# A change to a kernel

A Trainium2 kernel in Tile for eight cores. Each change is traced through the code before it is run; then its result is given, and at the end why.

## The inputs

From the reference program:

~~~python
D_MODEL = 1024
BATCH = 1
SEQ = 256
DEPTH = 2
HEAD_DIM = 64
ROPE_THETA = 10000.0
NORM_EPS = 1e-6
QUERY_BLOCK = 128
A_Q_HEADS = 8
A_KV_HEADS = 2
A_WINDOW = 128
B_HEADS = 8
C_HEADS = 8
C_PATTERNS = ((128, 1), (512, 4), (2048, 16))
D_HEADS = 8
MOBA_BLOCK = 256
MOBA_TOPK = 3
MOBA_Q_CHUNK = 16
PEER_HEADS = 8
PEER_N_KEYS = 128
PEER_N_EXPERTS = PEER_N_KEYS * PEER_N_KEYS
PEER_TOPK = 16
PEER_D_KEY = 256
PEER_TOKEN_CHUNK = 128
N_EVEN = (DEPTH + 1) // 2
N_ODD = DEPTH // 2
AB_IN = (A_Q_HEADS + 2 * A_KV_HEADS + 3 * B_HEADS) * HEAD_DIM
AB_OUT = (A_Q_HEADS + B_HEADS) * HEAD_DIM
CD_IN = 3 * (C_HEADS + D_HEADS) * HEAD_DIM
CD_OUT = (C_HEADS + D_HEADS) * HEAD_DIM
kernel_name = 'hybrid_swa_stick_dilated_moba_peer'
_drawn_inputs = setup_float32
def setup_float32(seed: int = 0) -> dict:
    key = jax.random.key(0)
    ks = jax.random.split(key, 21)
    D = D_MODEL
    def nrm(k, shape, scale):
        return jax.random.normal(k, shape, jnp.float32) * scale
    return {
        'x': nrm(ks[0], (BATCH, SEQ, D), 1.0),
        'c': nrm(ks[1], (BATCH, D), 1.0),
        'ada_w': nrm(ks[2], (DEPTH, D, 6 * D), 0.5 * D ** -0.5),
        'ada_b': nrm(ks[3], (DEPTH, 6 * D), 0.02),
        'norm_mix_g': 1.0 + nrm(ks[4], (DEPTH, D), 0.02),
        'norm_ffn_g': 1.0 + nrm(ks[5], (DEPTH, D), 0.02),
        'w_in_ab': nrm(ks[6], (N_EVEN, D, AB_IN), D ** -0.5),
        'w_out_ab': nrm(ks[7], (N_EVEN, AB_OUT, D), AB_OUT ** -0.5),
        'sinks_a': nrm(ks[8], (N_EVEN, A_Q_HEADS), 1.0),
        'qnorm_a': 1.0 + nrm(ks[9], (N_EVEN, HEAD_DIM), 0.02),
        'knorm_a': 1.0 + nrm(ks[10], (N_EVEN, HEAD_DIM), 0.02),
        'w_in_cd': nrm(ks[11], (N_ODD, D, CD_IN), D ** -0.5),
        'w_out_cd': nrm(ks[12], (N_ODD, CD_OUT, D), CD_OUT ** -0.5),
        'qnorm_c': 1.0 + nrm(ks[13], (N_ODD, HEAD_DIM), 0.02),
        'knorm_c': 1.0 + nrm(ks[14], (N_ODD, HEAD_DIM), 0.02),
        'qnorm_d': 1.0 + nrm(ks[15], (N_ODD, HEAD_DIM), 0.02),
        'knorm_d': 1.0 + nrm(ks[16], (N_ODD, HEAD_DIM), 0.02),
        'peer_wq': nrm(ks[17], (DEPTH, D, PEER_HEADS * PEER_D_KEY), D ** -0.5),
        'peer_subkeys': nrm(ks[18], (DEPTH, 2, PEER_N_KEYS, PEER_D_KEY // 2), (PEER_D_KEY // 2) ** -0.5),
        'peer_u': nrm(ks[19], (DEPTH, PEER_N_EXPERTS, D), D ** -0.5),
        'peer_v': nrm(ks[20], (DEPTH, PEER_N_EXPERTS, D), 1.0),
    }
def setup_float32(seed=0):
    import zlib
    import numpy as np
    out = dict(_drawn_inputs(seed))
    spreads = {}
    factors = {'norm_mix_g': 2.89,
     'sinks_a': 4.446,
     'qnorm_a': 6.495,
     'knorm_a': 5.92,
     'qnorm_c': 8.0,
     'knorm_c': 8.0,
     'qnorm_d': 8.0,
     'knorm_d': 8.0}
    for name, (base, spread) in spreads.items():
        noise = np.random.default_rng([zlib.crc32(name.encode()), seed]).standard_normal(out[name].shape)
        drawn = base * np.exp(spread * noise) if base else spread * noise
        out[name] = jnp.asarray(drawn.astype(out[name].dtype))
    for name, factor in factors.items():
        out[name] = (out[name] * factor).astype(out[name].dtype)
    return out
def setup_inputs():
    return {k: jnp.asarray(v).astype(jnp.bfloat16) for k, v in setup_float32(0).items()}
~~~

## The kernel

This version passes the check below. Parts that the changes do not touch are left out, as marked.

~~~python
import ml_dtypes
import numpy as np
import concourse.bass as bass
from concourse import mybir
F32 = mybir.dt.float32
BF = mybir.dt.bfloat16
I32 = mybir.dt.int32
ACT = mybir.ActivationFunctionType
ALU = mybir.AluOpType
AX = mybir.AxisListType
NPBF = ml_dtypes.bfloat16
GROUPS = [list(range(8))]
NEG = -1.0e9
EPS = 1e-6
# ... lines 15 to 25 left out
def _consts():
# ... lines 27 to 36 left out
    ma = lay(np.where((d >= 0) & (d <= 127), 0.0, NEG), 0.0)
# ... lines 38 to 46 left out
    cb = np.concatenate(
        [np.eye(128), np.ones((128, 128)), ma, mch.astype(np.float64), mcl, md, ms,
# ... lines 49 to 64 left out
def kernel(tc, ins, outs):
# ... lines 66 to 75 left out
    with ExitStack() as es:
        cst = es.enter_context(tc.tile_pool(name="cst", bufs=1))
        wts = es.enter_context(tc.tile_pool(name="wts", bufs=1))
        work = es.enter_context(tc.tile_pool(name="work", bufs=1))
        psp = es.enter_context(tc.tile_pool(name="psp", bufs=1, space=bass.MemoryType.PSUM))
# ... lines 81 to 85 left out
        def ps(dt=F32, n=512):
            return psp.tile([128, n], dt, name="mm", tag="mm", bufs=3)
        def pa(dt=F32, n=512):
            return psp.tile([128, n], dt, name="pa", tag="pa", bufs=3)
        def va():
            return psp.tile([128, 512], F32, name="va", tag="va", bufs=2)
        def wt(shape, dt, name, bufs=1, tag=None):
            return work.tile(shape, dt, name=name, tag=tag or name, bufs=bufs)
        big = []
        def bulk(out, in_):
            ins_ = dma(out=out, in_=in_)
            if len(big) >= 3:
                tc.add_manual_dep(ins_.ins, big[-3].ins.name,
                                  mybir.DependencyInfo(mybir.DependencyClass.Sync, mybir.DependencyReason.DATA),
                                  reason="few bulk loads in flight")
            big.append(ins_)
# ... lines 102 to 110 left out
        cond_i = cst.tile([128, 8], BF, name="cond_i")
        dma(out=cond_i[:], in_=ins["c"].rearrange("o (p k) -> (o p) k", p=128))
        ada = [None, None]
        asrc = [ins["ada_w"][l].rearrange("(p k) n -> p k n", p=128) for l in range(2)]
# ... lines 115 to 117 left out
        def load_ada1(h):
            a = wts.tile([128, 4, 768], BF, name="ada1", tag="ada1", bufs=1)
            for k in range(0, 4, 2):
                bulk(a[:, k : k + 2, :], asrc[1][:, 4 * h + k : 4 * h + k + 2, :])
            return a
        ident_t = cst.tile([128, 128], BF, name="ident")
        dma(out=ident_t[:], in_=ca_d[:])
        ident = ident_t[:]
        prm = cst.tile([48, 128], BF, name="prm")
        for i, nm in enumerate(("norm_mix_g", "norm_ffn_g")):
            dma(out=prm[16 * i : 16 * i + 16, :], in_=ins[nm].rearrange("l (r p) -> (l r) p", p=128))
        dma(out=prm[32:44, :], in_=ins["ada_b"].rearrange("l (b p) -> (l b) p", p=128))
        xn = work.tile([128, 2, 1024], BF, name="xn", tag="oall", bufs=2)
        dma(out=xn[:], in_=ins["x"].rearrange("o (i t) d -> t (o i) d", t=128))
        cf = cst.tile([128, cfn.shape[1]], F32, name="cf")
# ... lines 133 to 137 left out
        sel = cst.tile([128, 8], F32, name="sel")
        dma(out=sel[:], in_=e8_d[bass.ds(pid, 1), :].to_broadcast([128, 8]))
        win = [None, None]
        def load_win(l):
            win[l] = wts.tile([128, 8, 6, 64], BF, name="win", tag="win", bufs=1)
            if l == 0:
                w = ins["w_in_ab"][0]
                offs = [pid * 64, 768 + pid * 64, 512 + (pid // 4) * 64, 1280 + pid * 64,
                        640 + (pid // 4) * 64, 1792 + pid * 64]
            else:
                w = ins["w_in_cd"][0]
# ... lines 149 to 154 left out
        gq = cst.tile([128, 6, 64], BF, name="gq")
        for i, nm in enumerate(("qnorm_a", "knorm_a", "qnorm_c", "knorm_c", "qnorm_d", "knorm_d")):
            dma(out=gq[:, i, :], in_=ins[nm][0:1, :].to_broadcast([128, 64]))
        xo = cst.tile([128, 2, 128], BF, name="xo")
        dma(out=xo[:], in_=ins["x"].rearrange("o (i t) d -> t (o i) d", t=128)[:, :, bass.ds(pid * 128, 128)])
        cb = cst.tile([128, cbn.shape[1] - 256], BF, name="cb")
# ... lines 161 to 165 left out
        m_a, m_ch, m_cl, m_d, m_s, _ = take(386), take(386), take(386), take(386), take(384), take(128)
        iota8 = take(1024).rearrange("p (i t) -> p i t", t=8)
        sink = cst.tile([128, 1], BF, name="sink")
        with nc.allow_non_contiguous_dma(reason="one sink value"):
            dma(out=sink[:], in_=ins["sinks_a"][0:1, bass.ds(pid, 1)].to_broadcast([128, 1]))
        wout = [None, None]
        wq = [None, None]
        sk = cst.tile([128, 4, 128], BF, name="sk")
        def load_wout(l):
            wout[l] = wts.tile([128, 8, 128], BF, name="wout", tag="wout", bufs=1)
            w = ins["w_out_ab" if l == 0 else "w_out_cd"][0]
# ... lines 177 to 179 left out
        def load_wq(l):
            wq[l] = wts.tile([128, 8, 256], BF, name="wq", tag="wq", bufs=1)
            s = ins["peer_wq"][l].rearrange("(k p) n -> p k n", p=128)
            for k in range(0, 8, 4):
                bulk(wq[l][:, k : k + 4], s[:, k : k + 4])
        ci = cst.tile([128, 256], I32, name="ci")
        usrc = [ins["peer_u"][l].rearrange("(i e) d -> e i d", e=128) for l in range(2)]
        vsrc = [ins["peer_v"][l].rearrange("(i e) d -> e i d", e=128) for l in range(2)]
        V = {}
        UT = [None, None]
        def load_u(l):
            UT[l] = wts.tile([128, 16, 8, 128], BF, name="UT", tag="UT", bufs=1)
            for i in range(16):
                bulk(UT[l][:, i].rearrange("p k e -> p (k e)"), usrc[l][:, i, :])
        def load_v(l, h):
# ... lines 195 to 207 stand in the diff
        mean1 = cst.tile([128, 1], F32, name="mean1")
        dve.memset(mean1[:], 1.0 / 1024)
        ones2 = cst.tile([2, 128], F32, name="ones2")
        dve.memset(ones2[:], 1.0)
        cond = cst.tile([128, 8], F32, name="cond")
        dve.tensor_scalar(cond[:], cond_i[:], -80.0, None, ALU.max)
        act.activation(cond[:], cond[:], ACT.Exp, scale=-1.0)
        dve.tensor_scalar_add(cond[:], cond[:], 1.0)
        dve.reciprocal(cond[:], cond[:])
        dve.tensor_mul(cond[:], cond[:], cond_i[:])
        condb = cst.tile([128, 8, 2], BF, name="condb")
        dve.tensor_copy(condb[:, :, 0], cond[:])
        dve.tensor_sub(condb[:, :, 1], cond[:], condb[:, :, 0])
# ... lines 221 to 227 stand in the diff
        def mods_part(p, a, k0):
            for k in range(a.shape[1]):
                for b in range(6):
                    last = pe.matmul(p[:, 2 * b : 2 * b + 2], a[:, k, 128 * b : 128 * b + 128], condb[:, k0 + k, :],
                                     start=(k == 0 and b == 0), stop=(k == a.shape[1] - 1), skip_group_check=True)
            return last
        def mods(l, p, first=None):
            if l == 0:
                pt = ps(BF, 1024)
                pe.transpose(pt[:, 0:44], prm[0:44, :], ident[0:44, 0:44])
                dve.tensor_copy(prmT[:, 0:44], pt[:, 0:44])
            m = cst.tile([128, 6], F32, name=f"mods{l}")
            dve.reduce_sum(m[:], p[:, 0:12].rearrange("p (j a) -> p j a", a=2), axis=AX.X)
            if first is not None:
                dve.tensor_add(m[:], m[:], first[:])
            dve.tensor_add(m[:], m[:], prmT[:, 32 + 6 * l : 38 + 6 * l])
            ma = cst.tile([128, 8, 6], F32, name=f"mall{l}")
            allgather(ma[:], m[:], "R p f -> S p R f", "m")
            mvl = cst.tile([128, 6, 8], F32, name=f"mv{l}")
            dve.tensor_copy(mvl[:], ma[:].rearrange("p r f -> p (r f)").rearrange("p (j r) -> p j r", j=6))
            for i, j in enumerate((1, 4)):
                g = prmT[:, 16 * i + 8 * l : 16 * i + 8 * l + 8]
                dve.scalar_tensor_tensor(mvl[:, j], mvl[:, j], 1.0, g, ALU.add, ALU.mult)
            mv.append(mvl)
        def own_mods(l):
            mvl = mv[l]
            tmp = cst.tile([128, 6, 8], F32, name=f"mt{l}")
            dve.tensor_mul(tmp[:], mvl[:], sel[:].unsqueeze(1).to_broadcast([128, 6, 8]))
            ow = cst.tile([128, 6], F32, name=f"own{l}")
            dve.reduce_sum(ow[:], tmp[:], axis=AX.X)
            own.append(ow)
        p = ps()
        mods_part(p, ada0, 0)
        mods(0, p)
# ... lines 262 to 264 left out
        ssx = cst.tile([128, 2], F32, name="ssx")
        for t in range(2):
            act.activation(xbuf[:, 2048 + 1024 * t : 3072 + 1024 * t], xn[:, t], ACT.Square, scale=1.0 / 32, accum_out=ssx[:, t : t + 1])
            rsqrt(ssx[:, t : t + 1], ssx[:, t : t + 1])
            dve.tensor_scalar_mul(xr2[:, t], xn[:, t], ssx[:, t : t + 1])
        for t in range(2):
            for r4 in range(2):
                p = pa()
                for r in range(4):
                    c0 = (4 * r4 + r) * 128
                    pe.transpose(p[:, 128 * r : 128 * r + 128], xr2[:, t, c0 : c0 + 128], identf)
                (act.copy if r4 % 2 else dve.tensor_copy)(xrT[:, 4 * r4 : 4 * r4 + 4, 128 * t : 128 * t + 128],
                                                          p[:].rearrange("p (r t) -> p r t", r=4))
        xin = []
        for t in range(2):
            xa = wt([128, 8, 264], BF, f"xa{t}")
            h32 = work.tile([128, 8, 128], F32, name="h32", tag="oa", bufs=2)
            xv = xrT[:, :, 128 * t : 128 * t + 128]
            for r in range(8):
                dve.tensor_scalar(h32[:, r], xv[:, r], mv[0][:, 1, r : r + 1], mv[0][:, 0, r : r + 1], ALU.mult, ALU.add)
                if r % 4 == 3:
                    act.copy(xa[:, r - 3 : r + 1, 0:128], h32[:, r - 3 : r + 1])
                    dve.tensor_sub(xa[:, r - 3 : r + 1, 128:256], h32[:, r - 3 : r + 1], xa[:, r - 3 : r + 1, 0:128])
            xin.append(xa)
        vpads = []
        for dt in (F32, BF):
            vp = cst.tile([128, 2, 2, 128], dt, name=f"vpad{len(vpads)}")
            pool.memset(vp[:], 0.0)
# ... lines 293 to 312 stand in the diff
        dma(out=ci[:], in_=ci_d[:, 0:256])
        load_u(0)
        ada1 = load_ada1(0)
# ... lines 316 to 334 stand in the diff
            dve.tensor_copy(s2[:, :, 0], mv[l][:, j])
            dve.tensor_sub(s2[:, :, 1], mv[l][:, j], s2[:, :, 0])
            return s2
        def bias_in(l):
            s2 = shift_parts(l, 0, f"shm{l}")
            p = ps()
            for k in range(8):
                pe.matmul(p[0:2, 0:384], s2[:, k, :], win[l][:, k].rearrange("p j n -> p (j n)"), start=(k == 0), stop=(k == 7))
            r2 = cst.tile([2, 384], F32, name="binr")
            act.copy(r2[:], p[0:2, 0:384])
            p = ps()
            pe.matmul(p[:, 0:384], ones2[:], r2[:], start=True, stop=True)
            b = cst.tile([128, 384], F32, name=f"bin{l}")
            act.copy(b[:], p[:, 0:384])
            return b
        def bias_query(l):
            s2 = shift_parts(l, 3, f"shf{l}")
            p = ps()
            for i in range(2):
                for k in range(8):
                    pe.matmul(p[:, 2 * i : 2 * i + 2], wq[l][:, k, 128 * i : 128 * i + 128], s2[:, k, :],
                              start=(k == 0), stop=(k == 7))
            qb = cst.tile([128, 2], F32, name=f"qb{l}")
            dve.reduce_sum(qb[:], p[:, 0:4].rearrange("p (i a) -> p i a", a=2), axis=AX.X)
            p = ps()
            for i in range(2):
                qbb = wt([128, 128], F32, "qbb", 2)
                dve.tensor_copy(qbb[:], qb[:, i : i + 1].to_broadcast([128, 128]))
                pe.matmul(p[:, 128 * i : 128 * i + 128], qbb[:], skT[:, 2 * l + i], start=True, stop=True)
            b = cst.tile([128, 256], F32, name=f"bq{l}")
            act.copy(b[:], p[:, 0:256])
            return b
        def softmax_scores(l, t, qT, kT, masks):
            n = 128 * (t + 1)
            nk = n + 1 - l
            s = pa()
            pe.matmul(s[:, 0:n], qT, kT[:, 0:n], start=True, stop=False, skip_group_check=True)
            for i, m in enumerate(masks):
                pe.matmul(s[:, 0:nk], ident, m[:, 129 * t : 129 * t + nk], start=False, stop=(i == len(masks) - 1), skip_group_check=True)
            return s
        def softmax_probs(l, t, g, s, dt):
            idn = identf if dt == F32 else ident
            n = 128 * (t + 1)
            nk = n + 1 - l
# ... lines 379 to 387 stand in the diff
            dve.tensor_scalar_mul(pb[:, 0:n], pf[:, 0:n], l_[:])
            for j in range(t + 1):
                pe.transpose(p[:, 128 * j : 128 * j + 128], pb[:, 128 * j : 128 * j + 128], idn)
            (act.copy if g else dve.tensor_copy)(pT[:, 0:n], p[:, 0:n])
            return pT
        def stick_scores(t, qT, kT):
            z = pa()
            n = 128 * (t + 1)
            for j in range(t + 1):
                pe.matmul(z[:, 128 * j : 128 * j + 128], kT[:, 128 * j : 128 * j + 128], qT, start=(j == 0), stop=False, skip_group_check=True)
            pe.matmul(z[:, 0:n], ident, m_s[:, 128 * t : 128 * t + n], start=False, stop=True, skip_group_check=True)
            return z
        def stick_probs(t, z):
# ... lines 401 to 407 stand in the diff
            dve.tensor_add(zr[:, 0:n], e[:, 0:n], zr[:, 0:n])
# ... lines 409 to 424 stand in the diff
            for a in range(2):
                nn = 384 if l == 0 or a == 0 else 256
                for k in range(8):
                    last_in[l, t] = pe.matmul(p[:, 0:nn], xa[:, k, 128 * a : 128 * a + 128], w[:, k, 0:nn],
                                              start=(k == 0 and a == 0), stop=(k == 7 and a == 1), skip_group_check=True)
            vdst = vpad[:, t].rearrange("p g n -> p (g n)").rearrange("p (a n) -> p a n", n=64)[:, 0:4:3, :]
            if l == 0:
                pv = p[:, 0:256].rearrange("p (q g n) -> p q g n", q=2, g=2)
                act.mul(qkb[:, 0, 1], pv[:, 0, 1], 0.125)
                act.copy(qkb[:, 1, 1], pv[:, 1, 1])
                xq = pv[:, :, 0:1]
            else:
                xqt = wt([128, 256], F32, "xqt", 2)
                dve.scalar_tensor_tensor(xqt[:], p[:, 0:256], rstd[:], bias[:, 0:256], ALU.mult, ALU.add)
                xq = xqt[:].rearrange("p (q g n) -> p q g n", q=2, g=2)
            sq = wt([128, 2, H, 64], F32, f"xsq{l}", 2, "xsq")
            act.activation(sq[:], xq, ACT.Square, scale=0.125)
            ss = wt([128, 2 * H], F32, f"ss{l}", 2)
            dve.reduce_sum(ss[:], sq[:].rearrange("p q g n -> p (q g) n"), axis=AX.X)
            rsqrt(ss[:], ss[:])
            xs = wt([128, 2, H, 64], F32, f"xs{l}", 2, "xs")
            dve.tensor_mul(xs[:], xq, ss[:].rearrange("p (q g) -> p q g", q=2).unsqueeze(3).to_broadcast([128, 2, H, 64]))
            tb = wt([128, 2, H, 64], F32, f"tb{l}", 2, "tb")
            dve.tensor_mul(tb[:, :, :, 0:32], xs[:, :, :, 32:64], rs[l][:, t, :, :, 0:32])
            dve.tensor_mul(tb[:, :, :, 32:64], xs[:, :, :, 0:32], rs[l][:, t, :, :, 32:64])
            ta = wt([128, 2, H, 64], F32, f"ta{l}", 2, "xsq")
            dve.tensor_mul(ta[:], xs[:], rc[l][:, t])
            dve.tensor_add(qkb[:, :, 0:H], ta[:], tb[:])
            if l == 0:
                act.copy(vdst, p[:, 256:384].rearrange("p (g n) -> p g n", g=2))
# ... lines 455 to 462 stand in the diff
                    kTs[l, g] = wt([64, 256], F32, f"kT{g}")
                q = wt([64, 128], F32, f"qT{g}", 2)
                (dve.tensor_copy if g == 0 else act.copy)(q[:], p[0:64, 0:128])
                (act.copy if g == 0 else dve.tensor_copy)(kTs[l, g][:, 128 * t : 128 * t + 128], p[0:64, 128:256])
# ... lines 467 to 480 stand in the diff
                    last_pv[l, t] = pe.matmul(p[:, 0:128], vpad[:, j, g], P[:, 128 * j : 128 * j + 128],
                                              start=(g == 0 and j == 0), stop=(g == 1 and j == t), skip_group_check=True)
            n = 2 if l == 0 else 1
            oT = wt([128, n, 128], BF, f"oT{l}{t}")
            act.copy(oT[:, 0], p[:, 0:128])
            if l == 0:
# ... lines 487 to 493 stand in the diff
            for r in range(8):
                for a in range(n):
# ... lines 496 to 502 stand in the diff
            pay = wt([128, 264], BF, f"pay{t}", 2)
            act.activation(pay[:, 0:128], xn_[:], ACT.Copy, scale=gain)
# ... lines 505 to 525 stand in the diff
                for k in range(8):
                    for a in range(2):
                        last_q[l, t] = pe.matmul(p[:, 128 * i : 128 * i + 128], wq[l][:, k, 128 * i : 128 * i + 128],
# ... lines 529 to 534 stand in the diff
            pr_ = ps()
            dg = wt([128, 128], F32, "dg")
            dve.tensor_scalar_mul(dg[:], identf, rstd[:])
            pe.matmul(pr_[:, 0:128], nones, dg[:], start=True, stop=True)
            rbc = wt([128, 128], F32, "rbc", 2)
# ... lines 540 to 548 stand in the diff
            dve.scalar_tensor_tensor(sc[:], psc[:, 0:256], rstd[:], bq[:], ALU.mult, ALU.add)
            dve.scalar_tensor_tensor(sp[:].rearrange("p a n -> p (a n)"), sc[:].bitcast(I32), -128,
                                     ci[:], ALU.bitwise_and, ALU.bitwise_or)
            for a in range(2):
                scr = wt([128, 128], F32, "scr", 2)
                top16(v[:, a], sp[:, a, :].bitcast(F32), scr[:])
            cand = wt([128, 60], F32, "cand", 2)
            comb = wt([128, 60], I32, "comb", 2)
            ki = wt([128, 2, 16], I32, "ki", 2)
            vi = v[:].bitcast(I32)
            def pairs(dst, x1, x2, op):
                o0 = 0
                for a0, na, nb in ((0, 1, 16), (1, 3, 8), (4, 4, 3), (8, 8, 1)):
                    d = dst[:, o0 : o0 + na * nb].rearrange("p (a b) -> p a b", a=na)
                    dve.tensor_tensor(d, x1[:, a0 : a0 + na].unsqueeze(2).to_broadcast([128, na, nb]),
                                      x2[:, 0:nb].unsqueeze(1).to_broadcast([128, na, nb]), op)
                    o0 += na * nb
# ... lines 566 to 568 left out
            act.activation(cm[:], cm[:], ACT.Tanh, scale=0.5)
# ... lines 570 to 576 left out
            dve.tensor_scalar(e1[:], cm[:], -1.0, 1.0, ALU.mult, ALU.add)
            dve.reciprocal(e1[:], e1[:])
            dve.scalar_tensor_tensor(e1[:], cm[:], 1.0, e1[:], ALU.add, ALU.mult)
            dve.scalar_tensor_tensor(e1[:], cand[:], w[:, 15:16], e1[:], ALU.is_ge, ALU.mult)
            key = wt([128, 60], I32, "key", 2)
            dve.scalar_tensor_tensor(key[:], e1[:].bitcast(I32), -16384, comb[:], ALU.bitwise_and, ALU.bitwise_or)
            k16 = wt([128, 16], F32, "k16", 2)
            scr = wt([128, 128], F32, "scr", 2)
            top16(k16[:], key[:].bitcast(F32), scr[:, 0:60])
            R = wt([128, 3, 16], BF, "R", 2)
            kk = k16[:].bitcast(I32)
            gi = wt([128, 16], I32, "gi", 2)
            ab = wt([128, 2, 16], I32, "ab", 2)
            el = wt([128, 1], F32, "el", 2)
            dve.tensor_scalar(gi[:], kk, -16384, None, ALU.bitwise_and)
            dve.reduce_sum(el[:], gi[:].bitcast(F32), axis=AX.X)
            dve.tensor_scalar(ab[:, 0], kk, 7, 127, ALU.logical_shift_right, ALU.bitwise_and)
            dve.tensor_scalar(ab[:, 1], kk, 127, None, ALU.bitwise_and)
# ... lines 595 to 608 stand in the diff
                ob = wt([128, 128, 8], BF, "ob", 2)
                def bc(j):
                    return rt[:, j, t0 : t0 + 8].unsqueeze(1).to_broadcast([128, 128, 8])
                dve.tensor_tensor(oa[:], iota8, bc(0), ALU.is_equal)
                dve.tensor_tensor(ob[:], iota8, bc(1), ALU.is_equal)
                dve.tensor_mul(oa[:], oa[:], bc(2))
                for u0 in range(0, 8, 4):
                    p = ps()
# ... lines 617 to 626 stand in the diff
                for e in range(4):
# ... lines 628 to 728 stand in the diff
            dve.tensor_copy(xt[:], p[:, 0:128])
# ... lines 730 to 732 stand in the diff
~~~

## The check

Each version is built for the chip and then run in the instruction-level simulator with its race detector on. The run must end, and the outputs must be finite and agree with the reference within bounds. A version can fail by a data race, a semaphore race, a deadlock, NaN or inf, wrong values, a read of memory that it has not written, or a refusal by the build. The simulator fills memory that was never written with NaN and refuses most reads of bytes that still belong to an earlier tile. Tile gives a tile its slot at its first write; tiles of one tag take their slots in the order in which the code first writes them, while other ready work may be reordered; a deadlock over slots is found when the kernel is built. The race detector takes semaphore waits and drains, with what follows from them, as order. Queue order serves between TensorE's matmuls and transposes, except in the row-tile case below; on another engine it does not order a compute instruction's write after an earlier compute instruction's read, whatever the distance. It also counts as data races, when nothing orders them, two engines on one PSUM bank and 32-partition quadrant, reads included; two matmuls from different row tiles of one tiling mode into one bank and quadrant; and two Pool instructions in which different Q7 cores both read or both write the same 16 partitions, the cores being counted from each operand's start partition. A wait on an engine's compute instruction covers its earlier compute instructions. Most reads of SBUF or PSUM bytes last written under another tensor's name are refused, padding included.

## Change 1, to the kernel above

~~~diff
--- before.py
+++ after.py
@@ -195,13 +195,14 @@
             V[l, h] = wts.tile([128, 8, 1024], BF, name="V", tag="V", bufs=2)
             for j in range(8):
                 bulk(V[l, h][:, j, :], vsrc[l][:, 8 * h + j, :])
-        def transpose_u(l, blocks):
-            for i in blocks:
+        def transpose_u(l):
+            for i in range(16):
                 p = psp.tile([128, 8, 128], BF, name="tu", tag="mm", bufs=3)
                 for k in range(8):
                     pe.transpose(p[:, k, :], UT[l][:, i, k, :], ident)
                 act.copy(UT[l][:, i, 0:3], p[:, 0:3])
                 dve.tensor_copy(UT[l][:, i, 3:8], p[:, 3:8])
+                yield
         act.preload_act_table_set("natural_log_exp_and_others")
         onet = cst.tile([128, 1], F32, name="onet")
         dve.memset(onet[:], 1.0)
@@ -221,7 +222,13 @@
         prmT = cst.tile([128, 48], F32, name="prmT")
         mhalf = cst.tile([128, 4], F32, name="mhalf")
         dve.memset(mhalf[:], -0.5)
-        def rsqrt(o, i):
+        epst = cst.tile([128, 1], F32, name="epst")
+        dve.memset(epst[:], EPS)
+        def rsqrt(o, i, on_act=True):
+            if on_act:
+                act.activation(i, i, ACT.Ln, bias=epst[:])
+                act.activation(o, i, ACT.Exp, scale=-0.5)
+                return
             dve.tensor_scalar_add(i, i, EPS)
             pool.tensor_tensor(o, i, mhalf[:, 0 : o.shape[-1]], ALU.pow)
         mv, own = [], []
@@ -293,20 +300,21 @@
             vpads.append(vp)
         for col in (128, 385):
             dve.tensor_copy(m_a[:, col : col + 1], sink[:])
-        for i in (0, 2, 4):
-            pool.tensor_scalar(gq[:, i, :], gq[:, i, :], 0.125, None, ALU.mult)
         rc, rs = [], []
-        for n0, H in ((0, 1), (1, 2)):
+        def rope(n0, H):
             c_t = cst.tile([128, 2, 2, H, 64], F32, name=f"rc{n0}")
             s_t = cst.tile([128, 2, 2, H, 64], F32, name=f"rs{n0}")
             for g_ in range(H):
                 for qk in range(2):
+                    if qk == 0:
+                        pool.tensor_scalar(gq[:, 2 * (n0 + g_), :], gq[:, 2 * (n0 + g_), :], 0.125, None, ALU.mult)
                     g = gq[:, 2 * (n0 + g_) + qk, :].unsqueeze(1)
                     pool.tensor_mul(c_t[:, :, qk, g_], cosf, g.to_broadcast([128, 2, 64]))
                     pool.tensor_mul(s_t[:, :, qk, g_, 0:32], sinf[:, :, 0:32], g[:, :, 32:64].to_broadcast([128, 2, 32]))
                     pool.tensor_mul(s_t[:, :, qk, g_, 32:64], sinf[:, :, 32:64], g[:, :, 0:32].to_broadcast([128, 2, 32]))
             rc.append(c_t)
             rs.append(s_t)
+        rope(0, 1)
         load_wout(0)
         load_wq(0)
         dma(out=sk[:], in_=ins["peer_subkeys"].rearrange("l i n d -> n (l i) d"))
@@ -316,19 +324,20 @@
         load_v(0, 0)
         load_v(0, 1)
         xown = []
-        p = ps(BF, 1024)
-        for t in range(2):
-            pe.transpose(p[:, 128 * t : 128 * t + 128], xo[:, t, :], ident)
-        for t in range(2):
-            x_ = wt([128, 128], F32, f"xown{t}", 2)
-            dve.tensor_copy(x_[:], p[:, 128 * t : 128 * t + 128])
-            xown.append(x_)
+        def own_x():
+            p = ps(BF, 1024)
+            for t in range(2):
+                pe.transpose(p[:, 128 * t : 128 * t + 128], xo[:, t, :], ident)
+            for t in range(2):
+                x_ = wt([128, 128], F32, f"xown{t}", 2)
+                dve.tensor_copy(x_[:], p[:, 128 * t : 128 * t + 128])
+                xown.append(x_)
         skT = cst.tile([128, 4, 128], F32, name="skT")
-        def rstd_of(xa, t):
+        def rstd_of(xa, t, on_act):
             ss = wt([128, 1], F32, f"ssn{t}", 2)
             dve.reduce_sum(ss[:], xa[:, :, 256:258], axis=AX.XY)
             r = wt([128, 1], F32, f"rstd{t}", 2)
-            rsqrt(r[:], ss[:])
+            rsqrt(r[:], ss[:], on_act)
             return r
         def shift_parts(l, j, name):
             s2 = cst.tile([128, 8, 2], BF, name=name)
@@ -379,9 +388,9 @@
             nm = wt([128, 1], F32, "nm", 2)
             l_ = wt([128, 1], F32, "l", 2)
             pf = wt([128, 257], F32, "pf", 2)
-            pb = wt([128, 256], dt, f"pb{l}", 2, "pb")
-            pT = wt([128, 256], dt, f"pT{l}", 2, "pT")
-            p = pa(dt, 512)
+            pb = wt([128, 256], dt, f"pb{l}", 3, "pb")
+            pT = wt([128, 256], dt, f"pT{l}", 4, "pT")
+            p = ps(dt, 512)
             dve.tensor_reduce(nm[:], s[:, 0:nk], AX.X, ALU.max, negate=True)
             act.activation(pf[:, 0:nk], s[:, 0:nk], ACT.Exp, bias=nm[:], accum_out=l_[:])
             dve.reciprocal(l_[:], l_[:])
@@ -401,7 +410,7 @@
             n = 128 * (t + 1)
             e = wt([128, 256], F32, "ze", 2, "pf")
             act.activation(e[:, 0:n], z[:, 0:n], ACT.Abs)
-            zr = wt([128, 256], F32, "zr", 2, "pb")
+            zr = wt([128, 256], F32, "zr", 3, "pb")
             dve.tensor_scalar(zr[:, 0:n], z[:, 0:n], 0.0, None, ALU.max)
             act.activation(e[:, 0:n], e[:, 0:n], ACT.Exp, scale=-1.0)
             act.activation(e[:, 0:n], e[:, 0:n], ACT.Ln, bias=onet[:])
@@ -409,16 +418,16 @@
             pe.matmul(z[:, 0:n], tri, zr[:, 0:n], start=False, stop=(t == 0), skip_group_check=True)
             if t:
                 pe.matmul(z[:, 0:128], nones, zr[:, 128:256], start=False, stop=True, skip_group_check=True)
-            wT = wt([128, 256], F32, "wT", 2, "pT")
+            wT = wt([128, 256], F32, "wT", 4, "pT")
             act.activation(wT[:, 0:n], z[:, 0:n], ACT.Exp)
             return wT
         kTs = {}
         last_in, last_pv, last_out, last_hid = {}, {}, {}, {}
-        def mixer(l, t, xa, bias):
+        def mixer(l, t, xa, bias, res):
             H = 1 if l == 0 else 2
             dt = F32 if l == 0 else BF
             vpad = vpads[l]
-            rstd = rstd_of(xa, t) if l else None
+            rstd = rstd_of(xa, t, True) if l else None
             qkb = wt([128, 2, 2, 64], F32, "qkb", 2)
             w = win[l][:].rearrange("p k j n -> p k (j n)")
             p = ps()
@@ -455,8 +464,9 @@
             else:
                 dve.scalar_tensor_tensor(vdst, p[:, 256:384].rearrange("p (g n) -> p g n", g=2), rstd[:],
                                          bias[:, 256:384].rearrange("p (g n) -> p g n", g=2), ALU.mult, ALU.add)
+            yield
             def qkT(g):
-                p = pa()
+                p = ps()
                 for qk in range(2):
                     pe.transpose(p[0:64, 128 * qk : 128 * qk + 128], qkb[:, qk, g], identf)
                 if t == 0:
@@ -467,14 +477,21 @@
                 return q[:], kTs[l, g]
             if l == 0:
                 z = stick_scores(t, *qkT(1))
+                yield
                 s1 = softmax_scores(l, t, *qkT(0), [m_a])
+                yield
                 P2 = stick_probs(t, z)
+                yield
                 P1 = softmax_probs(l, t, 0, s1, dt)
             else:
                 s1 = softmax_scores(l, t, *qkT(0), [m_ch, m_cl])
+                yield
                 s2 = softmax_scores(l, t, *qkT(1), [m_d])
+                yield
                 P1 = softmax_probs(l, t, 0, s1, dt)
+                yield
                 P2 = softmax_probs(l, t, 1, s2, dt)
+            yield
             p = ps()
             for g, P in enumerate((P1, P2)):
                 for j in range(t + 1):
@@ -487,7 +504,7 @@
                 dve.tensor_sub(oT[:, 1], p[:, 0:128], oT[:, 0])
             oall = wt([128, 8, n, 128], BF, f"oall{l}", 2, "oall")
             allgather(oall[:], oT[:], "R p a f -> S p R a f", t)
-            return oall
+            res[t] = oall
         def project_out(l, t, oall):
             p = ps()
             n = 2 if l == 0 else 1
@@ -496,7 +513,7 @@
                     last_out[l, t] = pe.matmul(p[:, 0:128], wout[l][:, r, :], oall[:, r, a, :],
                                                start=(r == 0 and a == 0), stop=(r == 7 and a == n - 1))
             return p
-        def residual(p, gate, gain, t):
+        def residual(p, gate, gain, t, res):
             xn_ = wt([128, 128], F32, f"xown{t}", 2)
             dve.scalar_tensor_tensor(xn_[:], p[:, 0:128], gate, xown[t][:], ALU.mult, ALU.add)
             xown[t] = xn_
@@ -505,21 +522,22 @@
             sq = wt([128, 128], F32, f"psq{t}")
             dve.tensor_mul(sq[:], xn_[:], xn_[:])
             dve.scalar_tensor_tensor(pay[:, 128:256], xn_[:], gain, pay[:, 0:128], ALU.mult, ALU.subtract)
+            dve.memset(pay[:, 258:264], 0.0)
+            yield
             q = ps()
             pe.matmul(q[:, 0:1], sq[:], mean1[:], start=True, stop=True)
-            dve.memset(pay[:, 258:264], 0.0)
             dve.tensor_copy(pay[:, 256:257], q[:, 0:1])
             dve.tensor_sub(pay[:, 257:258], q[:, 0:1], pay[:, 256:257])
             xa = wt([128, 8, 264], BF, f"xa{t}")
             allgather(xa[:], pay[:], "R p f -> S p R f", t)
-            return xa
+            res[t] = xa
         def top16(v, src, scratch):
             dve.max(v[:, 0:8], src)
             dve.match_replace(scratch, v[:, 0:8], src, -3.0e38)
             dve.max(v[:, 8:16], scratch)
         last_q = {}
-        def route(l, t, xa, bq):
-            rstd = rstd_of(xa, t)
+        def route(l, t, xa, bq, res):
+            rstd = rstd_of(xa, t, False)
             qT = wt([128, 2, 128], F32, "qryT", 2)
             p = ps()
             for i in range(2):
@@ -529,6 +547,7 @@
                                                  xa[:, k, 128 * a : 128 * a + 128],
                                                  start=(k == 0 and a == 0), stop=(k == 7 and a == 1))
                 (act.copy if i else dve.tensor_copy)(qT[:, i], p[:, 128 * i : 128 * i + 128])
+            yield
             psc = ps()
             for i in range(2):
                 pe.matmul(psc[:, 128 * i : 128 * i + 128], qT[:, i], skT[:, 2 * l + i], start=True, stop=True)
@@ -540,9 +559,11 @@
             act.mul(rbc[:], pr_[:, 0:128], -1.0)
             hn = work.tile([128, 8, 128], F32, name="hn", tag="oa", bufs=2)
             hu = wt([128, 8, 128], BF, "hu", 2)
+            hus[t] = hu
             (pool if t else dve).tensor_mul(hn[:], xa[:, :, 0:128], rbc[:].unsqueeze(1).to_broadcast([128, 8, 128]))
             for r in range(8):
                 act.activation(hu[:, r], hn[:, r], ACT.Identity, bias=mv[l][:, 3, r : r + 1])
+            yield
             sc = wt([128, 256], F32, "sc", 1)
             sp = wt([128, 2, 128], I32, "spk", 1)
             v = wt([128, 2, 16], F32, "v16", 2)
@@ -595,14 +616,16 @@
             dve.reciprocal(el[:], el[:])
             act.copy(R[:, 0:2], ab[:])
             dve.tensor_scalar_mul(R[:, 2], gi[:].bitcast(F32), el[:])
+            yield
             p = ps(BF, 1024)
             pe.transpose(p[0:48, 0:128], R[:].rearrange("p j k -> p (j k)"), ident)
             RT = wt([48, 128], BF, "RT", 2)
             act.copy(RT[:], p[0:48, 0:128])
             rt = wt([128, 3, 16], BF, f"rt{t}", 2)
             alltoall(rt[:], RT[:], "R (j k) (S t) -> S (R k) j t", t, sizes=dict(j=3, k=16, t=16))
-            return rt, hu
-        def gates(l, t, rt):
+            res[t] = rt
+        hus = [None, None]
+        def gates(l, t, rt, res):
             G = wt([128, 128, 16], BF, "G", 2, "oall")
             for t0 in range(0, 16, 8):
                 oa = wt([128, 128, 8], BF, "oa", 2)
@@ -617,10 +640,12 @@
                     for u in range(4):
                         pe.matmul(p[:, 128 * u : 128 * u + 128], ob[:, :, u0 + u], oa[:, :, u0 + u], start=True, stop=True)
                     act.copy(G[:, :, t0 + u0 : t0 + u0 + 4], p[:].rearrange("p (t i) -> p i t", t=4))
+                    if t0 + u0 < 12:
+                        yield
             Gr = wt([128, 8, 16, 16], BF, "Gr", 2)
             alltoall(Gr[:], G[:].rearrange("p (s i) t -> p s i t", s=8), "R p S i t -> S p R i t", t)
-            return Gr
-        def hidden(l, t, hu):
+            res[t] = Gr
+        def hidden(l, t, hu, res):
             act_t = wt([128, 16, 128], BF, "act_t", 2)
             for i in range(0, 16, 4):
                 p = pa()
@@ -628,101 +653,170 @@
                     for k in range(8):
                         last_hid[l, t] = pe.matmul(p[:, 128 * e : 128 * e + 128], UT[l][:, i + e, k, :], hu[:, k, :],
                                                    start=(k == 0), stop=(k == 7))
+                    if e < 3:
+                        yield
                 act.activation(act_t[:, i : i + 4], p[:].rearrange("p (e t) -> p e t", e=4), ACT.Gelu)
-            return act_t
-        def combine(l, t, act_t, Gr):
+                yield
+            res[t] = act_t
+        def combine(l, t, act_t, Gr, res):
             for i in range(0, 16, 4):
                 av = act_t[:, i : i + 4].rearrange("p i (r t) -> p i r t", r=8)
                 dve.tensor_mul(av, av, Gr[:, :, i : i + 4, :].rearrange("p r i t -> p i r t"))
-            po = wt([128, 1024], BF, "po", 2)
+            po = wt([128, 1024], BF, "po", 2, "ob")
             for h in range(2):
                 acc = va()
                 for i in range(16):
                     pe.matmul(acc[:], act_t[:, i], V[l, i // 8][:, i % 8, 512 * h : 512 * h + 512], start=(i == 0), stop=(i == 15))
+                    if i % 4 == 3 and i < 15:
+                        yield
                 if h == 0:
                     act.copy(po[:, 0:512], acc[:])
+                    yield
                 else:
                     act.copy(po[:, 512:704], acc[:, 0:192])
                     dve.tensor_copy(po[:, 704:1024], acc[:, 192:512])
             pr = wt([128, 8, 128], BF, "pr", 2, "hu")
             alltoall(pr[:], po[:].rearrange("t (s f) -> t s f", s=8), "R t S f -> S t R f", t)
-            return pr
+            res[t] = pr
         def total(pr):
             p = ps()
             for r in range(8):
                 pe.matmul(p[:, 0:128], pr[:, r, :], ident, start=(r == 0), stop=(r == 7))
             return p
+        def run(g, n=1000):
+            for _ in range(n):
+                if next(g, g) is g:
+                    return False
+            return True
+        def weave(*gs, fill=None, every=1):
+            gs = list(gs)
+            n = 0
+            while gs:
+                for g in list(gs):
+                    if not run(g, 1):
+                        gs.remove(g)
+                    n += 1
+                    if fill is not None and n % every == 0:
+                        run(fill, 1)
         T = range(2)
-        oall = [mixer(0, t, xin[t], None) for t in T]
+        es.enter_context(tc.manual_schedule(engines={mybir.EngineType.PE}))
+        oall, xm, rt, at, Gr, pr, xf = ([None, None] for _ in range(7))
+        m = [mixer(0, t, xin[t], None, oall) for t in T]
+        run(m[0], 1)
+        run(m[1], 1)
+        own_x()
         own_mods(0)
         load_win(1)
-        xm = [None, None]
-        xm[0] = residual(project_out(0, 0, oall[0]), own[0][:, 2:3], own[0][:, 4:5], 0)
-        with tc.issue_after(last_out[0, 0].ins):
-            p = ps(BF, 1024)
-            for i in range(4):
-                pe.transpose(p[:, 128 * i : 128 * i + 128], sk[:, i, :], ident)
-            dve.tensor_copy(skT[:], p[:, 0:512].rearrange("p (i n) -> p i n", i=4))
-            bq = bias_query(0)
-        xm[1] = residual(project_out(0, 1, oall[1]), own[0][:, 2:3], own[0][:, 4:5], 1)
-        with tc.issue_after(last_pv[0, 0].ins):
-            transpose_u(0, range(0, 8))
-        with tc.issue_after(last_pv[0, 1].ins):
-            transpose_u(0, range(8, 16))
+        tu = transpose_u(0)
+        run(m[0], 1)
+        weave(m[0], m[1])
+        rope(1, 2)
+        tc.keep_in_program_order(act.preload_act_table_set("gelu_and_others"))
+        p = ps(BF, 1024)
+        for i in range(4):
+            pe.transpose(p[:, 128 * i : 128 * i + 128], sk[:, i, :], ident)
+        dve.tensor_copy(skT[:], p[:, 0:512].rearrange("p (i n) -> p i n", i=4))
+        run(tu, 4)
+        bq = bias_query(0)
+        o_ = [residual(project_out(0, t, oall[t]), own[0][:, 2:3], own[0][:, 4:5], t, xm) for t in T]
+        run(o_[0], 1)
+        run(tu, 2)
+        run(o_[0])
+        run(tu, 3)
+        run(o_[1], 1)
+        run(tu, 2)
+        run(o_[1])
+        run(tu)
         load_wout(1)
-        rh = [route(0, t, xm[t], bq) for t in T]
-        load_wq(1)
-        with tc.issue_after(last_q[0, 1].ins):
-            p = ps()
-            mods_part(p, ada1, 0)
-            m1 = cst.tile([128, 6], F32, name="mods1a")
-            dve.reduce_sum(m1[:], p[:, 0:12].rearrange("p (j a) -> p j a", a=2), axis=AX.X)
-        ada1 = load_ada1(1)
-        at, Gr = [None, None], [None, None]
-        Gr[0] = gates(0, 0, rh[0][0])
-        at[0] = hidden(0, 0, rh[0][1])
-        with tc.issue_after(last_hid[0, 0].ins):
-            p = ps()
-            mods_part(p, ada1, 4)
-            mods(1, p, m1)
-            own_mods(1)
-        Gr[1] = gates(0, 1, rh[1][0])
-        pr = [None, None]
-        pr[0] = combine(0, 0, at[0], Gr[0])
-        at[1] = hidden(0, 1, rh[1][1])
-        with tc.issue_after(last_hid[0, 1].ins):
-            bi = bias_in(1)
+        def ffn_front(l, side):
+            r = [route(l, t, xm[t], bq, rt) for t in T]
+            run(r[0], 2)
+            run(r[1], 2)
+            h0 = hidden(l, 0, hus[0], at)
+            run(r[0], 1)
+            run(h0, 12)
+            run(r[0])
+            g0 = gates(l, 0, rt[0], Gr)
+            run(r[1], 1)
+            run(h0)
+            side(0)
+            h1 = hidden(l, 1, hus[1], at)
+            run(h1, 4)
+            run(r[1])
+            for _ in range(4):
+                run(g0, 1)
+                run(h1, 2)
+            g1 = gates(l, 1, rt[1], Gr)
+            side(1)
+            for _ in range(4):
+                run(g1, 1)
+                run(h1, 1)
+            run(h1)
+            return [combine(l, 0, at[0], Gr[0], pr), lambda: combine(l, 1, at[1], Gr[1], pr)]
+        m1 = cst.tile([128, 6], F32, name="mods1a")
+        a1 = [ada1, None]
+        def side0(i):
+            p = ps()
+            if i == 0:
+                load_wq(1)
+                mods_part(p, a1[0], 0)
+                dve.reduce_sum(m1[:], p[:, 0:12].rearrange("p (j a) -> p j a", a=2), axis=AX.X)
+                a1[1] = load_ada1(1)
+            else:
+                mods_part(p, a1[1], 4)
+                mods(1, p, m1)
+                own_mods(1)
+        c0, c1 = ffn_front(0, side0)
+        tc.keep_in_program_order(act.preload_act_table_set("natural_log_exp_and_others"))
         load_u(1)
-        xf, oall = [None, None], [None, None]
-        xf[0] = residual(total(pr[0]), own[0][:, 5:6], own[1][:, 1:2], 0)
-        oall[0] = mixer(1, 0, xf[0], bi)
-        pr[1] = combine(0, 1, at[1], Gr[1])
+        bi = bias_in(1)
+        run(c0)
+        c1 = c1()
+        run(c1, 4)
+        f0 = residual(total(pr[0]), own[0][:, 5:6], own[1][:, 1:2], 0, xf)
+        run(f0, 1)
+        run(c1, 2)
+        run(f0)
+        run(c1)
         load_v(1, 0)
         load_v(1, 1)
-        xf[1] = residual(total(pr[1]), own[0][:, 5:6], own[1][:, 1:2], 1)
-        oall[1] = mixer(1, 1, xf[1], bi)
-        with tc.issue_after(last_in[1, 1].ins):
-            bq = bias_query(1)
-        xm = [None, None]
-        for t in T:
-            xm[t] = residual(project_out(1, t, oall[t]), own[1][:, 2:3], own[1][:, 4:5], t)
-        with tc.issue_after(last_pv[1, 0].ins):
-            transpose_u(1, range(0, 8))
-        with tc.issue_after(last_in[1, 1].ins):
-            transpose_u(1, range(8, 16))
-        rh = [route(1, t, xm[t], bq) for t in T]
-        Gr[0] = gates(1, 0, rh[0][0])
-        at[0] = hidden(1, 0, rh[0][1])
-        Gr[1] = gates(1, 1, rh[1][0])
-        pr[0] = combine(1, 0, at[0], Gr[0])
-        at[1] = hidden(1, 1, rh[1][1])
+        tu = transpose_u(1)
+        ma = mixer(1, 0, xf[0], bi, oall)
+        run(ma, 1)
+        f1 = residual(total(pr[1]), own[0][:, 5:6], own[1][:, 1:2], 1, xf)
+        run(f1, 1)
+        run(ma, 1)
+        run(f1)
+        run(ma, 1)
+        run(tu, 2)
+        mb = mixer(1, 1, xf[1], bi, oall)
+        run(ma, 1)
+        run(tu, 1)
+        run(ma, 1)
+        run(mb, 1)
+        run(ma)
+        bq = bias_query(1)
+        weave(mb, fill=tu)
+        tc.keep_in_program_order(act.preload_act_table_set("gelu_and_others"))
+        o0 = residual(project_out(1, 0, oall[0]), own[1][:, 2:3], own[1][:, 4:5], 0, xm)
+        run(o0, 1)
+        run(tu, 1)
+        run(o0)
+        run(tu, 2)
+        o1 = residual(project_out(1, 1, oall[1]), own[1][:, 2:3], own[1][:, 4:5], 1, xm)
+        run(o1, 1)
+        run(tu, 2)
+        run(o1)
+        run(tu)
+        c0, c1 = ffn_front(1, lambda i: None)
+        run(c0)
+        c1 = c1()
         of = out.rearrange("o (i t) d -> t (o i) d", t=128)
-        for t in T:
-            if t:
-                pr[1] = combine(1, 1, at[1], Gr[1])
+        def finish(t):
             p = total(pr[t])
             xl = wt([128, 128], BF, "xl", 2)
             dve.scalar_tensor_tensor(xl[:], p[:, 0:128], own[1][:, 5:6], xown[t][:], ALU.mult, ALU.add)
+            yield
             p = ps(BF, 1024)
             pe.transpose(p[:, 0:128], xl[:], ident)
             xt = wt([128, 128], BF, "xt", 2)
@@ -730,3 +824,10 @@
             fin = wt([128, 8, 128], BF, "fin", 2, "hu")
             allgather(fin[:], xt[:], "R p f -> S p R f", t)
             dma(out=of[:, t, :], in_=fin[:].rearrange("p r f -> p (r f)"))
+        run(c1, 4)
+        e0 = finish(0)
+        run(e0, 1)
+        run(c1, 1)
+        run(e0)
+        run(c1)
+        run(finish(1))
~~~

### Trace

1. The hunks in order.
 - `transpose_u` becomes a generator (tag mm, 3 banks, `UT` rewritten in place).
 - `epst` is new. `rsqrt` gains an Ln/Exp path on ScalarE.
 - The `gq` scaling moves into `rope(n0, H)`; `rope(0, 1)` runs at once and `rope(1, 2)` later.
 - `own_x` is deferred. `rstd_of` takes `on_act`.
 - Tag pb goes from 2 to 3 and pT from 2 to 4. `softmax_probs` and `qkT` take banks from mm instead of pa.
 - `mixer`, `residual`, `route`, `gates`, `hidden` and `combine` become generators that store into lists. `po` moves to tag ob.
 - `run`, `weave`, `manual_schedule` for TensorE, two kinds of table preload, `ffn_front` and `finish` are new. The `issue_after` blocks go.

2. `rsqrt`. `epst` is [128,1] F32, memset before the first call, and legal as a ScalarE pointer bias. `act.activation(i, i, ACT.Ln, bias=epst[:])` followed by `Exp, scale=-0.5` gives (i+eps)^-0.5, which equals the Pool `pow`. The inputs are sums of squares, so i+eps is positive and no NaN arises. With o equal to i, the same elements are read and written. The Trainium skill states that ln and exp share the set `natural_log_exp_and_others`. It puts exp error at some 165 ULP, about 2e-5 relative: far from fp32-exact, but on a scale common to a whole row. In `route` the call passes `False`, so the Pool form stays there. This closes, with a small reserve over top-k ties.

3. `rope`. Before, indices 0, 2 and 4 of `gq` were scaled. Now n0=0, g_=0 gives 0; n0=1, g_=0 gives 2; g_=1 gives 4, each before its first product (`if qk == 0`). `rc`/`rs` get index 0, then 1, and `rs[1]` is first read by `mixer(1, 0, ...)`, traced after `rope(1, 2)`. All Pool operands start at partition 0, so each core keeps its own partitions. Closed.

4. Names before use. `xown` is filled by `own_x()` before the first `residual` body. `hus` is assigned before any `route` body runs. `skT` is written before `bias_query(0)`. `bq` and `xm` in `ffn_front` bind late, and by the second call hold layer 1 values. `mv[1]` and `own[1]` are appended in `side0(1)`, before `bias_in(1)` and `f0`. `pay[:, 258:264]` is still memset before the gather.

5. Yield counts.
 - `route` has 3 yields: `run(r[0], 2)` stops after `hu`, `run(r[0], 1)` before the transpose, `run(r[0])` ends, setting `rt[0]` before `gates(l, 0, rt[0], Gr)`. `hus[0]` and `hus[1]` exist when `hidden` takes them.
 - `gates` yields at 0, 4 and 8, so four calls finish it, and both loops give four.
 - `hidden` yields 16 times: h0 gets 12 then the rest; h1 gets 4+8+4, then `run(h1)`. `at[0]` and `Gr[0]` are set before `combine(l, 0, ...)` takes them, and the lambda delays t=1.
 - `combine` has 7 yields: 4 in the first half, 3 in the second, then the exchange.
 - The layer 1 `ma` gets five single steps (input, s1, s2, P1, P2) and `run(ma)` for the product.
 - `tu` in layer 1: 2+1+5 (the fill)+1+2+2 = 13, and `run(tu)` does the other 3 before `hidden`. In layer 0: 4+2+3+2 = 11, then the rest.
 Every result is filled before it is read.

6. Can program order on TensorE deadlock over mm? Each tile must find one of 3 banks without a release that hangs on a later TensorE instruction. `po0` and `po1` are written eagerly in the list for `o_`. `run(o_[0], 1)` reads `po0`, then two `tu` tiles and `q` come while `po1` waits for `run(o_[1], 1)`. With `po1` live, two banks serve the others. If slots went round as a ring, `q` would wait for `po1`; its reader is a VectorE operation needing only `po1`, `own[0]` and `xown[1]`, and VectorE is not held to program order. No cycle.

7. mm in `ffn_front`. `psc` is read by `sc` after the second yield. After `run(r[0], 2)` `psc0` is live; in `run(r[1], 2)` the tiles are `p1` (freed by the two `qT` copies), `psc1`, `pr_1`. The peak is `psc0`, `psc1`, `pr_1`: three of three. Even in a ring, `psc1` would wait only for `sc0`, which reads `psc0`, `rstd` and `bq`. `run(r[0], 1)` frees `psc0` before r0's transpose tile and `side(0)`; `run(r[1], 1)` frees `psc1`. Closed, though tight.

8. pa, 3 banks. Layer 0 order: z0, then s1_0, z1, P2_0 (last use of z0), s1_1, P1_0, P2_1, P1_1. The fourth tile, s1_1, comes after `act.activation(wT...)` on z0, so z0's bank is free; live are s1_0, z1, s1_1. In layer 1 s1 and s2 of `ma` end before `mb` takes its own. `hidden` holds one bank mid-group while `gates` uses mm. va: two halves in sequence over 2 banks. Closed.

9. SBUF tags in the new order.
 - pT: wT0, pT0, wT1, pT1 make four live at most, against 4 buffers. pb is consumed within its segment.
 - ob: the four `ob` tiles of a layer precede `po0` and `po1`; a `po` is freed by its exchange. Both shapes are 2048 bytes per partition.
 - hu: hu0, hu1, pr0, pr1, and at the end pr0, fin0, pr1, fin1. `fin0` comes after both `hidden` calls, so hu1 is free.
 - xa: 1 buffer per t. `xm[0]`'s last read is `hn` in segment 2 of `route`; the next write is in `f0`. `xf[0]` ends in segment 1 of `ma`, before `o0`.
 - oall: G0 comes after both `project_out` calls.
 - kT: `kTs[0, g]` is made by m[0] before m[1] writes columns 128:256; z0 runs before `weave`, s1_0 before s1_1.
 - psq, sc, spk and dg are single, each ended before the same tag's next first write.
 Code order itself is thus a valid schedule for every tag.

10. Weight reloads. `load_win(1)` follows both input segments. `load_wout(1)` follows both `project_out(0, t)`. `load_wq(1)` follows segment 1 of both routes and `bias_query(0)`. `load_ada1(1)` follows `mods_part` on half 0. `load_u(1)` follows both `hidden`; `load_v(1, *)` follows `run(c1)`. `bulk`'s dependency points only to earlier loads. No cycle. The collectives' helper bodies are left out, so their staging cannot be traced; the calls remain in one order for all cores.

11. Space and engines. pb adds 1 × 1024 bytes, pT adds 2 × 1024, and losing the po tag frees 2 × 2048, so SBUF shrinks. PSUM stays 3+3+2 = 8 banks. Could an ACTIVATE meet the wrong table? The Trainium skill says a back-end pass normally puts a load before each activation needing one, and the preloads sit at boundaries between the Exp/Ln and Gelu phases. The removed `issue_after` blocks gave only queue order; data dependencies still order their contents.

12. Weighing. No step found a certain fault. The riskiest new access is the `psc` pair held over a yield in three mm banks; it closes on `dve.scalar_tensor_tensor(sc[:], psc[:, 0:256], ...)`, which needs no later TensorE work. Remaining doubt lies in the left-out collective helpers and in the last bits of the Ln/Exp form. The forecast is a pass.

Verdict before the run: it passes the check (chance of passing: 82 in 100).

### Result

The version passed the check.

## Why change 1 passed

A near version deadlocked:

~~~text
concourse.bass_interp.DeadlockException: Deadlock detected!
Tile pT0_513 (needed by I-520, InstTensorCopy from kernel.py::400) is waiting for a slot of tag 'pT' of pool 'work' (bufs=2); all of that tag's slots are held by wT_496, wT_507.
Tile wout_858 (needed by I-859, InstDMACopy from kernel.py::96) is waiting for a slot of tag 'wout' (without tag= or offset=, a tile's tag is its name) of pool 'wts' (bufs=1); all of that tag's slots are held by wout_312.
Tile wq_1245 (needed by I-1246, InstDMACopy from kernel.py::96) is waiting for a slot of tag 'wq' (without tag= or offset=, a tile's tag is its name) of pool 'wts' (bufs=1); all of that tag's slots are held by wq_315.
[cut]
~~~

From that version to this one:

~~~diff
--- before.py
+++ after.py
@@ -389,7 +389,7 @@
             l_ = wt([128, 1], F32, "l", 2)
             pf = wt([128, 257], F32, "pf", 2)
-            pb = wt([128, 256], dt, f"pb{l}", 2, "pb")
-            pT = wt([128, 256], dt, f"pT{l}", 2, "pT")
-            p = pa(dt, 512)
+            pb = wt([128, 256], dt, f"pb{l}", 3, "pb")
+            pT = wt([128, 256], dt, f"pT{l}", 4, "pT")
+            p = ps(dt, 512)
             dve.tensor_reduce(nm[:], s[:, 0:nk], AX.X, ALU.max, negate=True)
             act.activation(pf[:, 0:nk], s[:, 0:nk], ACT.Exp, bias=nm[:], accum_out=l_[:])
@@ -411,5 +411,5 @@
             e = wt([128, 256], F32, "ze", 2, "pf")
             act.activation(e[:, 0:n], z[:, 0:n], ACT.Abs)
-            zr = wt([128, 256], F32, "zr", 2, "pb")
+            zr = wt([128, 256], F32, "zr", 3, "pb")
             dve.tensor_scalar(zr[:, 0:n], z[:, 0:n], 0.0, None, ALU.max)
             act.activation(e[:, 0:n], e[:, 0:n], ACT.Exp, scale=-1.0)
@@ -419,5 +419,5 @@
             if t:
                 pe.matmul(z[:, 0:128], nones, zr[:, 128:256], start=False, stop=True, skip_group_check=True)
-            wT = wt([128, 256], F32, "wT", 2, "pT")
+            wT = wt([128, 256], F32, "wT", 4, "pT")
             act.activation(wT[:, 0:n], z[:, 0:n], ACT.Exp)
             return wT
@@ -467,5 +467,5 @@
             yield
             def qkT(g):
-                p = pa()
+                p = ps()
                 for qk in range(2):
                     pe.transpose(p[0:64, 128 * qk : 128 * qk + 128], qkb[:, qk, g], identf)
@@ -663,5 +663,5 @@
                 av = act_t[:, i : i + 4].rearrange("p i (r t) -> p i r t", r=8)
                 dve.tensor_mul(av, av, Gr[:, :, i : i + 4, :].rearrange("p r i t -> p i r t"))
-            po = wt([128, 1024], BF, "po", 2)
+            po = wt([128, 1024], BF, "po", 2, "ob")
             for h in range(2):
                 acc = va()
@@ -709,5 +709,6 @@
         load_win(1)
         tu = transpose_u(0)
-        weave(*[run_ for run_ in (m[0], m[1])])
+        run(m[0], 1)
+        weave(m[0], m[1])
         rope(1, 2)
         tc.keep_in_program_order(act.preload_act_table_set("gelu_and_others"))
~~~

Tag `pT` could most easily have broken. The final product of `mixer` reads `P1` (g=0) before `P2` (g=1), and TensorE keeps the code's order, so a `wT` is not released until the same t's `pT0` is copied.

The near version wove both generators in lockstep: both `stick_probs` came before either layer 0 `softmax_probs`. Its message shows the result: `wT_496` and `wT_507` hold both slots, and `pT0_513` waits in I-520, the copy of `p` into `pT`. The product that would free `wT_496` needs that copy first. The `wout_858` and `wq_1245` waits are likely consequences.

Two edits remove the cycle. `wT = wt([128, 256], F32, "wT", 4, "pT")` and its `pT` twin give four slots for the layer's four tiles. `run(m[0], 1)` before `weave(m[0], m[1])` puts `m[0]` one step ahead, so its `pT0` is written before the second `wT`. Either alone would likely suffice for this tag (not run).

The rules come from the message (slots of a tag must be released) and from the code (`manual_schedule` on TensorE, the order of the product's loop).

On a chip. No chip run of this version is shown, and a pass in the simulator leaves that open.

The trace in hindsight. The forecast was right. Step 9 decided it: it set wT0, pT0, wT1, pT1 against 4 buffers, the tag that failed in the near version. Step 8 gave the staggered order that puts P1_0 before P2_1. Step 12 ranked the `psc` pair as riskiest instead; no run shows trouble there. Step 10 left the collective helpers' staging open because those lines are left out, and step 11 rested on the back end's table loads. The pass settles step 10's doubt, and step 12's doubt over the Ln/Exp form, for the simulator only; nothing printed shows whether the simulator models the active table, so step 11's point stays open.

To carry over. When generators are woven under a fixed TensorE order, list per tag the tiles that only a matmul releases and that are written before the first such matmul, and check that the buffers cover every tile of that list up to the last one that matmul itself needs (here `wT`, `wT`, `pT0`: three in lockstep, two when staggered).
